# # Stick-breaking attention in layer 1: reordering the softplus and weight-split work on the scalar and vector engines, moving the rounding of the hi/lo split to the vector engine, reordering each head pair, and preloading an activation table

A Trainium2 kernel in raw Bass, reviewed for correctness before it was run.

## The reference

~~~python
import math
import jax
import jax.numpy as jnp
from jax import lax
import numpy as np
D_MODEL = 1024
BATCH = 1
SEQ = 512
DEPTH = 2
HEAD_DIM = 64
MLA_HEADS = 8
MLA_NOPE = 64
MLA_ROPE = 32
MLA_V = 64
MLA_Q_LORA = 384
MLA_KV_LORA = 256
ROPE_THETA = 10000.0
MOBA_HEADS = 8
MOBA_BLOCK = 256
MOBA_TOPK = 3
MOBA_QCHUNK = 32
SB_HEADS = 16
Q_BLOCK = 128
NUM_BUCKETS = 32
MAX_DISTANCE = 128
RMS_EPS = 1e-6
D_FF = -(-8 * D_MODEL // (3 * 256)) * 256
N_EVEN = (DEPTH + 1) // 2
N_ODD = DEPTH // 2
AB_IN = MLA_Q_LORA + MLA_KV_LORA + MLA_ROPE + 3 * MOBA_HEADS * HEAD_DIM
AB_OUT = MLA_HEADS * MLA_V + MOBA_HEADS * HEAD_DIM
SB_WIDTH = SB_HEADS * HEAD_DIM
kernel_name = 'hybrid_mla_moba_stickbreaking'
def rmsnorm(x, g):
    xf = x.astype(jnp.float32)
    y = xf * lax.rsqrt(jnp.mean(xf * xf, axis=-1, keepdims=True) + RMS_EPS)
    return (y * g.astype(jnp.float32)).astype(x.dtype)
def rope(x, pos):
    half = x.shape[-1] // 2
    inv_freq = ROPE_THETA ** (-jnp.arange(half, dtype=jnp.float32) / half)
    ang = pos.astype(jnp.float32)[:, None] * inv_freq[None, :]
    cos, sin = jnp.cos(ang), jnp.sin(ang)
    x1 = x[..., :half].astype(jnp.float32)
    x2 = x[..., half:].astype(jnp.float32)
    return jnp.concatenate([x1 * cos - x2 * sin, x1 * sin + x2 * cos], axis=-1).astype(x.dtype)
def t5_bucket(rel):
    max_exact = NUM_BUCKETS // 2
    rel = jnp.maximum(rel, 0)
    large = max_exact + (jnp.log(jnp.maximum(rel, max_exact).astype(jnp.float32) / max_exact)
                         / math.log(MAX_DISTANCE / max_exact) * (NUM_BUCKETS - max_exact)).astype(jnp.int32)
    large = jnp.minimum(large, NUM_BUCKETS - 1)
    return jnp.where(rel < max_exact, rel, large)
def mla_attention(c_q, c_kv, k_rope_in, q_norm_g, w_uq, kv_norm_g, w_ukv, pos):
    B, S, _ = c_q.shape
    q = jnp.einsum('bsr,rhd->bhsd', rmsnorm(c_q, q_norm_g),
                   w_uq.reshape(MLA_Q_LORA, MLA_HEADS, MLA_NOPE + MLA_ROPE))
    q_nope = q[..., :MLA_NOPE]
    q_rope = rope(q[..., MLA_NOPE:], pos)
    kv = jnp.einsum('bsr,rhd->bhsd', rmsnorm(c_kv, kv_norm_g),
                    w_ukv.reshape(MLA_KV_LORA, MLA_HEADS, MLA_NOPE + MLA_V))
    k_nope, v = kv[..., :MLA_NOPE], kv[..., MLA_NOPE:]
    k_rope = rope(k_rope_in, pos)
    scale = (MLA_NOPE + MLA_ROPE) ** -0.5
    n_blk = S // Q_BLOCK
    qn = q_nope.reshape(B, MLA_HEADS, n_blk, Q_BLOCK, MLA_NOPE).transpose(2, 0, 1, 3, 4)
    qr = q_rope.reshape(B, MLA_HEADS, n_blk, Q_BLOCK, MLA_ROPE).transpose(2, 0, 1, 3, 4)
    kpos = jnp.arange(S)
    def block(args):
        i, qn_b, qr_b = args
        logits = (jnp.einsum('bhqd,bhkd->bhqk', qn_b, k_nope)
                  + jnp.einsum('bhqd,bkd->bhqk', qr_b, k_rope)).astype(jnp.float32) * scale
        qpos = i * Q_BLOCK + jnp.arange(Q_BLOCK)
        logits = jnp.where(kpos[None, :] <= qpos[:, None], logits, -jnp.inf)
        p = jax.nn.softmax(logits, axis=-1).astype(v.dtype)
        return jnp.einsum('bhqk,bhkd->bhqd', p, v)
    out = lax.map(block, (jnp.arange(n_blk), qn, qr))
    return out.transpose(1, 0, 3, 2, 4).reshape(B, S, MLA_HEADS * MLA_V)
def moba_attention(q, k, v, rel_bias):
    B, H, S, d = q.shape
    nb = -(-S // MOBA_BLOCK)
    pad = nb * MOBA_BLOCK - S
    kp = jnp.pad(k, ((0, 0), (0, 0), (0, pad), (0, 0)))
    vp = jnp.pad(v, ((0, 0), (0, 0), (0, pad), (0, 0)))
    kb = kp.reshape(B, H, nb, MOBA_BLOCK, d)
    vb = vp.reshape(B, H, nb, MOBA_BLOCK, d)
    kbar = jnp.mean(kb.astype(jnp.float32), axis=3).astype(k.dtype)
    kk = min(MOBA_TOPK, max(nb - 1, 1))
    scale = d ** -0.5
    n_chunk = S // MOBA_QCHUNK
    qc_all = q.reshape(B, H, n_chunk, MOBA_QCHUNK, d).transpose(2, 0, 1, 3, 4)
    b_idx = jnp.arange(B)[:, None, None, None]
    h_idx = jnp.arange(H)[None, :, None, None]
    bias_t = rel_bias.T
    offs = jnp.arange(MOBA_BLOCK)
    def chunk(args):
        i, q_c = args
        qpos = i * MOBA_QCHUNK + jnp.arange(MOBA_QCHUNK)
        own = (i * MOBA_QCHUNK) // MOBA_BLOCK
        gate = jnp.einsum('bhqd,bhnd->bhqn', q_c, kbar).astype(jnp.float32)
        gate = jnp.where(jnp.arange(nb) < own, gate, -jnp.inf)
        _, idx = lax.top_k(gate, kk)
        valid = idx < own
        kg = kb[b_idx, h_idx, idx]
        vg = vb[b_idx, h_idx, idx]
        rel_sel = qpos[None, None, :, None, None] - (idx[..., None] * MOBA_BLOCK + offs)
        bias_sel = bias_t[h_idx[..., None], t5_bucket(rel_sel)].astype(jnp.float32)
        l_sel = jnp.einsum('bhqd,bhqknd->bhqkn', q_c, kg).astype(jnp.float32) * scale + bias_sel
        l_sel = jnp.where(valid[..., None], l_sel, -jnp.inf)
        k_own = lax.dynamic_slice_in_dim(kp, own * MOBA_BLOCK, MOBA_BLOCK, axis=2)
        v_own = lax.dynamic_slice_in_dim(vp, own * MOBA_BLOCK, MOBA_BLOCK, axis=2)
        rel_own = qpos[:, None] - (own * MOBA_BLOCK + offs)[None, :]
        bias_own = jnp.transpose(rel_bias[t5_bucket(rel_own)], (2, 0, 1)).astype(jnp.float32)
        l_own = jnp.einsum('bhqd,bhnd->bhqn', q_c, k_own).astype(jnp.float32) * scale + bias_own
        l_own = jnp.where(rel_own >= 0, l_own, -jnp.inf)
        logits = jnp.concatenate([l_sel.reshape(B, H, MOBA_QCHUNK, kk * MOBA_BLOCK), l_own], axis=-1)
        p = jax.nn.softmax(logits, axis=-1).astype(v.dtype)
        p_sel = p[..., :kk * MOBA_BLOCK].reshape(B, H, MOBA_QCHUNK, kk, MOBA_BLOCK)
        p_own = p[..., kk * MOBA_BLOCK:]
        return (jnp.einsum('bhqkn,bhqknd->bhqd', p_sel, vg)
                + jnp.einsum('bhqn,bhnd->bhqd', p_own, v_own))
    out = lax.map(chunk, (jnp.arange(n_chunk), qc_all))
    return out.transpose(1, 0, 3, 2, 4).reshape(B, S, H * d)
def stick_breaking_attention(q, k, v):
    B, H, S, d = q.shape
    scale = d ** -0.5
    n_blk = S // Q_BLOCK
    qb = q.reshape(B, H, n_blk, Q_BLOCK, d).transpose(2, 0, 1, 3, 4)
    kpos = jnp.arange(S)
    def block(args):
        i, q_b = args
        qpos = i * Q_BLOCK + jnp.arange(Q_BLOCK)
        strict = kpos[None, :] < qpos[:, None]
        z = jnp.einsum('bhqd,bhkd->bhqk', q_b, k).astype(jnp.float32) * scale
        log_beta = jax.nn.log_sigmoid(z)
        log_1m = jnp.where(strict, jax.nn.log_sigmoid(-z), 0.0)
        acc = lax.cumsum(log_1m, axis=3, reverse=True) - log_1m
        w = jnp.where(strict, jnp.exp(log_beta + acc), 0.0)
        return jnp.einsum('bhqk,bhkd->bhqd', w.astype(v.dtype), v)
    out = lax.map(block, (jnp.arange(n_blk), qb))
    return out.transpose(1, 0, 3, 2, 4).reshape(B, S, H * d)
def setup_inputs(seed: int = 0) -> dict:
    key = jax.random.key(seed)
    ks = jax.random.split(key, 17)
    def nrm(k, shape, fan_in):
        return jax.random.normal(k, shape, jnp.float32) * (fan_in ** -0.5)
    def gain(k, shape):
        return 1.0 + 0.05 * jax.random.normal(k, shape, jnp.float32)
    return {
        'x': jax.random.normal(ks[0], (BATCH, SEQ, D_MODEL), jnp.float32),
        'mix_pre_g': gain(ks[1], (DEPTH, D_MODEL)),
        'mix_post_g': gain(ks[2], (DEPTH, D_MODEL)),
        'ffn_pre_g': gain(ks[3], (DEPTH, D_MODEL)),
        'ffn_post_g': gain(ks[4], (DEPTH, D_MODEL)),
        'ab_w_in': nrm(ks[5], (N_EVEN, D_MODEL, AB_IN), D_MODEL),
        'mla_q_norm_g': gain(ks[6], (N_EVEN, MLA_Q_LORA)),
        'mla_w_uq': nrm(ks[7], (N_EVEN, MLA_Q_LORA, MLA_HEADS * (MLA_NOPE + MLA_ROPE)), MLA_Q_LORA),
        'mla_kv_norm_g': gain(ks[8], (N_EVEN, MLA_KV_LORA)),
        'mla_w_ukv': nrm(ks[9], (N_EVEN, MLA_KV_LORA, MLA_HEADS * (MLA_NOPE + MLA_V)), MLA_KV_LORA),
        'ab_w_out': nrm(ks[10], (N_EVEN, AB_OUT, D_MODEL), AB_OUT),
        'rel_bias': 0.5 * jax.random.normal(ks[11], (NUM_BUCKETS, MOBA_HEADS), jnp.float32),
        'sb_w_qkv': nrm(ks[12], (N_ODD, D_MODEL, 3 * SB_WIDTH), D_MODEL),
        'sb_w_out': nrm(ks[13], (N_ODD, SB_WIDTH, D_MODEL), SB_WIDTH),
        'ffn_w_gate_up': nrm(ks[14], (DEPTH, D_MODEL, 2 * D_FF), D_MODEL),
        'ffn_w_down': nrm(ks[15], (DEPTH, D_FF, D_MODEL), D_FF),
    }
def reference(x, mix_pre_g, mix_post_g, ffn_pre_g, ffn_post_g, ab_w_in, mla_q_norm_g, mla_w_uq,
              mla_kv_norm_g, mla_w_ukv, ab_w_out, rel_bias, sb_w_qkv, sb_w_out, ffn_w_gate_up, ffn_w_down):
    B, S, _ = x.shape
    pos = jnp.arange(S)
    o1 = MLA_Q_LORA
    o2 = o1 + MLA_KV_LORA
    o3 = o2 + MLA_ROPE
    h = x
    for layer in range(DEPTH):
        u = rmsnorm(h, mix_pre_g[layer])
        if layer % 2 == 0:
            e = layer // 2
            proj = u @ ab_w_in[e]
            mla_out = mla_attention(proj[..., :o1], proj[..., o1:o2], proj[..., o2:o3],
                                    mla_q_norm_g[e], mla_w_uq[e], mla_kv_norm_g[e], mla_w_ukv[e], pos)
            qkv = proj[..., o3:].reshape(B, S, 3, MOBA_HEADS, HEAD_DIM).transpose(2, 0, 3, 1, 4)
            moba_out = moba_attention(qkv[0], qkv[1], qkv[2], rel_bias)
            mixed = jnp.concatenate([mla_out, moba_out], axis=-1) @ ab_w_out[e]
        else:
            o = layer // 2
            qkv = (u @ sb_w_qkv[o]).reshape(B, S, 3, SB_HEADS, HEAD_DIM).transpose(2, 0, 3, 1, 4)
            mixed = stick_breaking_attention(qkv[0], qkv[1], qkv[2]) @ sb_w_out[o]
        h = h + rmsnorm(mixed, mix_post_g[layer])
        u = rmsnorm(h, ffn_pre_g[layer])
        gu = u @ ffn_w_gate_up[layer]
        f = (jax.nn.silu(gu[..., :D_FF]) * gu[..., D_FF:]) @ ffn_w_down[layer]
        h = h + rmsnorm(f, ffn_post_g[layer])
    return h
_drawn_inputs = setup_inputs
def setup_inputs(seed=0):
    import zlib
    import numpy as np
    out = dict(_drawn_inputs(seed))
    spreads = {}
    factors = {}
    for name, (base, spread) in spreads.items():
        noise = np.random.default_rng([zlib.crc32(name.encode()), seed]).standard_normal(out[name].shape)
        drawn = base * np.exp(spread * noise) if base else spread * noise
        out[name] = jnp.asarray(drawn.astype(out[name].dtype))
    for name, factor in factors.items():
        out[name] = (out[name] * factor).astype(out[name].dtype)
    return out
~~~

## The kernel before

This version passed the check below.

Parts that the change does not touch are left out, as marked.

~~~python
import math
from contextlib import ExitStack
import numpy as np
import concourse.bass as bass
from concourse import mybir
F32 = mybir.dt.float32
F32R = mybir.dt.float32r
BF16 = mybir.dt.bfloat16
ALU = mybir.AluOpType
ACT = mybir.ActivationFunctionType
P = 128
T = 512
TT = T // P
D = 1024
KD = D // P
FF = 2816
KF = FF // P
EPS = 1e-6
NEG = -1e30
HD = 64
ROPE = 32
QL, KVL = 384, 256
KQ, KKV = QL // P, KVL // P
MLA_QH = HD + ROPE
MLA_SCALE = float(MLA_QH) ** -0.5
SCALE = float(HD) ** -0.5
THETA = 10000.0
NBUCKET, MAXDIST = 32, 128
O1, O2, O3 = QL, QL + KVL, QL + KVL + ROPE
MLA_PAIRS, MOBA_PAIRS, SB_PAIRS = 4, 4, 8
NH0 = 2 * (MLA_PAIRS + MOBA_PAIRS)
NH1 = 2 * SB_PAIRS
ROW_AT = {3: 0, 2: 512, 0: 896, 1: 1024}
COL_AT = {0: 0, 1: 512, 3: 896, 2: 1024}
CW = 1280
NSLOT = 3
AHEAD = 2
CH_IN = 0
CH_MLA = CH_IN + 6
CH_MOBA = CH_MLA + 2 * MLA_PAIRS
# ... lines 41 to 43 left out
CH_SB = CH_DN0 + 3 * KD
# ... lines 45 to 47 left out
CH_END = CH_DN1 + 3 * KD
DN_PARTS = ((0, 8), (8, 7), (15, 7))
G_MIX_PRE, G_MIX_POST, G_FFN_PRE, G_FFN_POST, G_Q, G_KV, G_ROWS = 0, 16, 32, 48, 64, 67, 69
# ... lines 51 to 86 left out
def bass_hybrid_two_layers(nc, x, mix_pre_g, mix_post_g, ffn_pre_g, ffn_post_g, ab_w_in,
# ... lines 88 to 91 left out
    bias_t = nc.dram_tensor("bias_by_distance", [8, P, 640], F32, kind="Internal")
# ... lines 93 to 112 left out
    with ctx:
        def sem(name):
            return ctx.enter_context(nc.semaphore(name))
        def sb(stack, name, shape, dt=F32):
            return stack.enter_context(nc.sbuf_tensor(name, shape, dt))
        hT = sb(ctx, "residual", [P, KD, T])
        uh = sb(ctx, "u_hi", [P, KD, T], F32R)
        with ExitStack() as s:
            F = sb(s, "block_out", [P, KD, T])
# ... lines 122 to 199 left out
        ps = ctx.enter_context(nc.psum_tensor("banks", [P, 8, T], F32))
# ... lines 201 to 204 left out
        SC, PT, O_BANK, P_BANK = banks(0), banks(3), 6, 7
        ZB = [banks(0), banks(3)]
# ... lines 207 to 252 left out
        def ukv(c):
            p, j = (c - CH_MLA) // 2, (c - CH_MLA) % 2
            return (ukv_in[p % 2], 48 * (p // 2 + 1)) if 0 <= p < MLA_PAIRS and j == 1 else None
        def split_hi(act, c, also=None):
            if c.c0 >= CH_END:
                return
# ... lines 259 to 261 left out
            if c.c0 >= NSLOT:
                act.wait_ge(w_used, c.n - NSLOT + 1)
            act.activation(wh[:, c.slot, :], raw[:, c.slot, :], ACT.Copy).then_inc(w_hi, 1)
        def split_lo(dve, c):
            if c.c0 >= CH_END:
                return
# ... lines 268 to 283 left out
        def stat_pe(pe, k, b, adds=None):
            if adds is not None:
                pe.wait_ge(sq_added, adds)
                for t in range(TT):
                    last = nc.tensor.matmul(bank(b)[:, t:t + 1], acc[:, t * P:(t + 1) * P], ones[:, 0:1],
                                            start=True, stop=True)
                last.then_inc(st_sum, 1)
        def stat_pe_spread(pe, k, b):
            pe.wait_ge(st_diag, k + 1)
            nc.tensor.matmul(bank(b), ones[:, :], diag[:, :, :].rearrange("p t n -> p (t n)"),
                             start=True, stop=True).then_inc(st_bc, 1)
        def stat_act(act, k, src, width):
            if src is None:
                act.wait_ge(ssx_ready, TT)
                src = ssx[:, :]
            else:
                act.wait_ge(st_sum, k)
            act.activation(rms[:, :], src, ACT.Sqrt, bias=eps_t[:, 0:1], scale=1.0 / width).then_inc(st_rms, 1)
        def stat_dve(dve, k, b, dst):
            dve.wait_ge(st_rms, k + 1)
            nc.vector.reciprocal(rinv[:, :], rms[:, :]).then_inc(st_rinv, 1)
# ... lines 305 to 307 left out
            for t in range(TT):
                last = nc.vector.tensor_scalar(diag[:, t, :], ident[:, :], rinv[:, t:t + 1], None, ALU.mult)
            last.then_inc(st_diag, 1)
            dve.wait_ge(st_bc, k + 1)
            nc.vector.tensor_copy(dst[:, :], bank(b)).then_inc(st_r, 1)
        def square(act, src, n, k):
            if n == 0:
# ... lines 315 to 331 left out
        def f_pe(pe, chunks, fn, n, operands, f0, b):
# ... lines 333 to 336 left out
            for c, kt in chunks:
                pe.wait_ge(w_lo, c.n + 1)
                for k in range(kt):
# ... lines 340 to 343 left out
                    at += 1
                last.then_inc(w_used, 1)
        def f_act(act, last_chunk, b, n, first, k):
            act.wait_ge(w_used, last_chunk.n + 1)
            act.activation(F[:, n, :] if isinstance(n, int) else F[:, bass.ds(n, 1), :], bank(b), ACT.Copy)
            if first:
# ... lines 350 to 382 left out
        def res_dve_branch(dve, r, n, g_post):
            if n >= 2:
                dve.wait_ge(res_h, KD * r + n - 1)
            nc.vector.scalar_tensor_tensor(tf[:, n % 2, :], F[:, n, :], gains[:, g_post + n:g_post + n + 1],
                                           r_post[:, :], ALU.mult, ALU.mult).then_inc(res_t, 1)
        def res_dve(dve, r, k, g_post, g_pre):
            stat_dve(dve, k, 0, r_post)
            dve.wait_ge(st_r, k + 1)
            for n in range(KD + 1):
                if n < KD:
# ... lines 393 to 405 left out
        def res_pool(pool, r, k, more):
            for n in range(KD):
                pool.wait_ge(res_t, KD * r + n + 1)
                nc.gpsimd.tensor_tensor(hT[:, n, :], hT[:, n, :], tf[:, n % 2, :], ALU.add).then_inc(res_h, 1)
                if more and n > 1:
                    add_squares(pool, n - 1, k + 1)
# ... lines 412 to 426 left out
        def gu_pe(pe, ch, l, k):
            def tile(n0, i, k_outer=False):
                c, b = gu_chunk(ch, n0, i), 2 * (n0 % 3)
                for half in range(2):
# ... lines 431 to 435 left out
                    project(pe, bank(b + half), cc, KD, P, 0, P, uh, ul,
                            x_ready=(u_ready, KD * (2 * l + 1)) if n0 == 0 else None).then_inc(w_used, 1)
            def base_wait(l, n0, i, half):
                return 2 * KF * l + 2 * (n0 - 3) + half + 1 + i * 6
# ... lines 440 to 447 left out
        def gu_act(act, ch, l, k):
            def hi(n0, i):
                act.wait_ge(act_mul, KF * l + n0 + i * 3 + 1)
                o = hidh[:, n0, :] if isinstance(i, int) else hidh[:, bass.ds(i * 3 + n0, 1), :]
                act.activation(o, us[:, n0 % 3, :], ACT.Copy).then_inc(hid_hi, 1)
            def tile(n0, i, first=False):
                c = gu_chunk(ch, n0, i)
                split_hi(act, c.later(AHEAD))
# ... lines 456 to 477 left out
        def gu_dve(dve, ch, l, k):
            def lo(n0, i):
# ... lines 480 to 482 left out
                nc.vector.tensor_tensor(o, us[:, n0 % 3, :], h.bitcast(F32), ALU.subtract).then_inc(hid_lo, 1)
            def tile(n0, i, first=False):
                c, b = gu_chunk(ch, n0, i), n0 % 3
                split_lo(dve, c.later(AHEAD))
                if first:
                    split_lo(dve, c.later(AHEAD + 1))
                    stat_dve(dve, k, 6, r_pre)
                    dve.wait_ge(st_r, k + 1)
                dve.wait_ge(w_used, c.n + 1)
                nc.vector.tensor_tensor(gs[:, b, :], bank(2 * b), r_pre[:, :], ALU.mult).then_inc(gu_read, 1)
                if not first:
                    split_lo(dve, c.later(AHEAD + 1))
                dve.wait_ge(w_used, c.n + 2)
                nc.vector.tensor_tensor(us[:, b, :], bank(2 * b + 1), r_pre[:, :], ALU.mult).then_inc(gu_read, 1)
                if not first:
                    lo(n0 - 1, i)
# ... lines 499 to 505 left out
        DN_TURNS = (KD - 2) // 2
# ... lines 507 to 517 left out
        def dn_pe(pe, ch, fn, l):
            def operands(ready):
# ... lines 520 to 523 left out
                return at
            def tile(n0, i, first=False):
                f_pe(pe, dn_chunks(ch, n0, i), fn, n0 + i * 2, operands(first), 1, 6 + n0 % 2)
            tile(0, 0, True)
# ... lines 528 to 533 left out
        def dn_act(act, ch, k):
            def tile(n0, i, first=False):
                c = Chunk(ch + 3 * n0, i, 6)
                for j in range(3):
# ... lines 538 to 556 left out
        IN_TILES = [(0, P), (P, P), (2 * P, P), (O1, P), (O1 + P, P), (O2 - HD, MLA_QH)]
# ... lines 558 to 562 left out
        ROPE_ROWS = slice(HD, HD + ROPE)
# ... lines 564 to 580 left out
        def item_done(eng, it):
            if it[5]:
                eng.wait_ge(w_used, it[3] + 1)
            else:
                eng.wait_ge(pj_mm, inner_order[it[:3]] + 1)
        def head_of(it):
            return 2 * it[1] + it[2]
        def item_pe(pe, it):
# ... lines 589 to 608 left out
            else:
                mm = project(pe, b, c, KD, P, 0, P, uh, ul)
            mm.then_inc(w_used if last else pj_mm, 1)
        tf_of = {}
        for it in items:
# ... lines 614 to 629 left out
        def buffer_free(eng, it):
# ... lines 631 to 635 left out
            elif kind in ("bq", "bk"):
                eng.wait_ge(sc_done, 3 * 2 * max(p - 1, MLA_PAIRS))
            if kind == "vt" and p >= 2:
                eng.wait_ge(pv_done, 2 * (p - 1))
        def item_act(act, it):
# ... lines 641 to 648 left out
            if kind == "vt":
# ... lines 650 to 654 left out
                act.activation(a, src[:, :, 0, :], ACT.Copy)
                act.activation(b, src[:, :, 1, :], ACT.Copy).then_inc(pj_hi, 1)
                return
            (hi, _), rows = qk_dst(it)
            if kind == "mq":
                act.wait_ge(rp_done, head_of(it) + 2)
            else:
                act.wait_ge(pj_read, order[it[:3]] + 1)
            act.activation(hi, tf[rows, n_tf(it) % 2, :], ACT.Copy).then_inc(pj_hi, 1)
        def item_dve(dve, it):
            if it is None:
# ... lines 666 to 689 left out
            nc.vector.scalar_tensor_tensor(tf[rows, tb, :], bank(P_BANK)[rows, :], scale, r[rows, :],
                                           ALU.mult, ALU.mult).then_inc(pj_read, 1)
            if kind in ("mv", "bv"):
                return
# ... lines 694 to 696 left out
            dve.wait_ge(pj_hi, split_order[it[:3]] + 1)
            nc.vector.tensor_tensor(lo, tf[rows, tb, :], hi.bitcast(F32), ALU.subtract).then_inc(pj_lo, 1)
        def item_pool(pool, it):
            if it is not None and it[0] == "mq":
# ... lines 701 to 705 left out
        def scores_pe(pe, hh):
            p, e = hh // 2, hh % 2
            pe.wait_ge(pj_lo, 1 + max(lo_order[("mk", p, e)], lo_order[("mq", p, e)]) if p < MLA_PAIRS
                       else 1 + lo_order[("bk", p, 0)])
            if hh == 0:
# ... lines 711 to 723 left out
        def scores_dve(dve, hh):
# ... lines 725 to 741 left out
            dve.wait_ge(sc_read, hh + 1)
            nc.vector.tensor_scalar(nmx[:, :], mx[:, :], -1.0, None, ALU.mult).then_inc(mx_neg, 1)
        def exp_act(act, hh):
            act.wait_ge(mx_neg, hh + 1)
# ... lines 746 to 768 left out
        def probs_act(act, hh):
            act.wait_ge(pt_done, hh + 1)
            if hh:
                act.wait_ge(pv_done, hh)
            act.activation(pth[:, :], PT[:, 0:CW], ACT.Copy).then_inc(pt_hi, 1)
        def probs_dve(dve, hh):
            dve.wait_ge(pt_hi, hh + 1)
# ... lines 776 to 791 left out
        def o_act(act, p):
            act.wait_ge(pv_done, 2 * p + 2)
            act.activation(oh[p], bank(O_BANK), ACT.Copy).then_inc(o_hi, 1)
        def o_dve(dve, p):
            dve.wait_ge(o_hi, p + 1)
            nc.vector.tensor_tensor(ol[p], bank(O_BANK), oh[p].bitcast(F32), ALU.subtract).then_inc(o_lo, 1)
        def sb_item_pe(pe, p, par, j):
            first = isinstance(p, int) and p == 0 and j == 0
            if not first:
                pe.wait_ge(qj_read, p * 4 + j)
            if j < 3:
                c = sb_chunk(p, j)
                pe.wait_ge(w_lo, c.n + 1)
                x_ready = (u_ready, KD * 2) if first else None
                project(pe, bank(P_BANK), c, KD, P, 0, P, uh, ul, x_ready=x_ready).then_inc(w_used, 1)
            else:
                tb = tf_sb(par, 2)
                for t in range(TT):
                    mm = nc.tensor.transpose(bank(P_BANK)[:, t * P:(t + 1) * P], tf[:, tb, t * P:(t + 1) * P],
                                             ident[:, :])
                mm.then_inc(qj_mm, 1)
        def tf_sb(par, j):
            return (par * 3 + j) % 2
        def sb_chunk(p, j):
            c = Chunk(CH_SB + j)
            c.turn, c.n = c.turn + p, c.n + p * 3
            return c
        def sb_later(p, j, k):
            c = Chunk(CH_SB + j + k)
            c.turn, c.n = c.turn + p, c.n + p * 3
            return c
        def sb_item_act(act, p, par, j):
            if j < 3:
                split_hi(act, sb_later(p, j, AHEAD))
            if j == 2:
                return
            if j == 3:
                act.wait_ge(qj_mm, p + 1)
                if not isinstance(p, int) or p >= 2:
                    act.wait_ge(sv_done, 2 * p - 2)
                elif p == 0:
                    act.wait_ge(v1_ready, 1)
                src = bank(P_BANK).rearrange("p (t h n) -> p t h n", t=TT, h=2)
                a, b = v_views(sv[0], par)
                act.activation(a, src[:, :, 0, :], ACT.Copy)
                act.activation(b, src[:, :, 1, :], ACT.Copy).then_inc(qj_hi, 1)
                return
            act.wait_ge(qj_read, p * 4 + j + 1)
            if not isinstance(p, int) or p >= 2:
                act.wait_ge(z_done, 2 * p - 2)
            act.activation(sq[2 * j][:, par, :], tf[:, tf_sb(par, j), :], ACT.Copy).then_inc(qj_hi, 1)
        def sb_item_dve(dve, p, par, j, k_stat=None):
            if j < 3:
                split_lo(dve, sb_later(p, j, AHEAD))
                if k_stat is not None:
                    stat_dve(dve, k_stat, 0, r_pre)
                    dve.wait_ge(st_r, k_stat + 1)
                dve.wait_ge(w_used, sb_chunk(p, j).n + 1)
                if not (isinstance(p, int) and p == 0):
                    dve.wait_ge(qj_mm, p)
                nc.vector.scalar_tensor_tensor(tf[:, tf_sb(par, j), :], bank(P_BANK), -SCALE if j == 0 else 1.0,
                                               r_pre[:, :], ALU.mult, ALU.mult).then_inc(qj_read, 1)
                if j == 2:
                    return
                dve.wait_ge(qj_hi, p * 3 + j + 1)
                nc.vector.tensor_tensor(sq[2 * j + 1][:, par, :], tf[:, tf_sb(par, j), :],
                                        sq[2 * j][:, par, :].bitcast(F32), ALU.subtract).then_inc(qj_lo, 1)
                return
            dve.wait_ge(qj_hi, p * 3 + 3)
            src = bank(P_BANK).rearrange("p (t h n) -> p t h n", t=TT, h=2)
            for x in range(2):
                ins = nc.vector.tensor_tensor(v_views(sv[1], par)[x], src[:, :, x, :],
                                              v_views(sv[0], par)[x].bitcast(F32), ALU.subtract)
            ins.then_inc(qj_read, 1)
        def z_pe(pe, p, par, e, first=False):
            hh = p * 2 + e
            pe.wait_ge(qj_lo, p * 2 + 2)
            if not (isinstance(p, int) and hh < 2):
                pe.wait_ge(w_exp, hh - 1)
            rows = slice(HD * e, HD * e + HD)
            Z = ZB[e]
            for j in (0, 1, 3, 2):
                w, at = T - P * j, COL_AT[j]
                k = slice(j * P, (j + 1) * P)
                mm3(Z[:, at:at + w], sq[2][rows, par, k], sq[3][rows, par, k],
                    sq[0][rows, par, P * j:T], sq[1][rows, par, P * j:T], start=(j != 3), stop=False)
                mm = nc.tensor.matmul(Z[:, at:at + P], identb[:, :], big[:, :], start=False, stop=False,
                                      skip_group_check=True)
            mm.then_inc(z_done, 1)
        def z_dve_clamp(dve, p, e):
            dve.wait_ge(z_done, p * 2 + e + 1)
            if not (isinstance(p, int) and p * 2 + e == 0):
                dve.wait_ge(ns_lo, p * 2 + e)
            nc.vector.tensor_scalar(lsp[:, :], ZB[e][:, 0:CW], -40.0, None, ALU.max).then_inc(z_min, 1)
        def z_act(act, p, e):
            hh = p * 2 + e
            act.wait_ge(z_min, hh + 1)
            act.activation(lsp[:, :], lsp[:, :], ACT.Exp, scale=-1.0).then_inc(z_exp, 1)
            act.wait_ge(z_exp, hh + 1)
            act.activation(lsp[:, :], lsp[:, :], ACT.Ln, bias=1.0).then_inc(z_ln, 1)
        def z_dve(dve, p, e):
            hh = p * 2 + e
            dve.wait_ge(z_ln, hh + 1)
            nc.vector.scalar_tensor_tensor(lsp[:, :], lsp[:, :], -1.0, ZB[e][:, 0:CW], ALU.mult, ALU.min)\
                .then_inc(ns_f, 1)
        def ns_act(act, p, e, first=False):
            hh = p * 2 + e
            act.wait_ge(ns_f, hh + 1)
            if not first:
                act.wait_ge(c_done, hh)
            act.activation(nsh[:, :], lsp[:, :], ACT.Copy).then_inc(ns_hi, 1)
        def ns_dve(dve, p, e):
            dve.wait_ge(ns_hi, p * 2 + e + 1)
            nc.vector.tensor_tensor(nsl[:, :], lsp[:, :], nsh[:, :].bitcast(F32), ALU.subtract).then_inc(ns_lo, 1)
        def c_pe(pe, p, e):
            hh = p * 2 + e
            pe.wait_ge(ns_lo, hh + 1)
            Z = ZB[e]
            for j in range(TT):
                for jj in range(j, TT):
                    at, w = COL_AT[j] + (jj - j) * P, T - P * jj
                    lt = negtri if jj == j else negones
                    for n in (nsh, nsl):
                        mm = nc.tensor.matmul(Z[:, at:at + w], lt[:, :], n[:, COL_AT[jj]:COL_AT[jj] + w],
                                              start=False, stop=False, skip_group_check=True)
            mm.then_inc(c_done, 1)
        def w_act(act, p, e, first=False):
            hh = p * 2 + e
            act.wait_ge(c_done, hh + 1)
            if not first:
                act.wait_ge(sw_lo, hh)
            act.activation(wf[:, :], ZB[e][:, 0:CW], ACT.Exp, scale=-1.0).then_inc(w_exp, 1)
        def w_dve(dve, p, e, first=False):
            hh = p * 2 + e
            dve.wait_ge(w_exp, hh + 1)
            if not first:
                dve.wait_ge(sv_done, hh - 1)
            nc.vector.tensor_copy(swh[:, e, :], wf[:, :]).then_inc(sw_hi, 1)
        def w_pool(pool, p, e):
            pool.wait_ge(sw_hi, p * 2 + e + 1)
            nc.gpsimd.tensor_tensor(swl[:, e, :], wf[:, :], swh[:, e, :].bitcast(F32), ALU.subtract)\
                .then_inc(sw_lo, 1)
        def sb_pv_pe(pe, p, par, e):
            hh = p * 2 + e
            pe.wait_ge(sw_lo, hh + 1)
            if e == 0:
                pe.wait_ge(qj_read, p * 4 + 4)
                if not (isinstance(p, int) and p == 0):
                    pe.wait_ge(so_lo_s, p)
            values(bank(O_BANK), sv, par, e, swh[:, e, :], swl[:, e, :], 0).then_inc(sv_done, 1)
        def sb_o_act(act, p):
            act.wait_ge(sv_done, p * 2 + 2)
            o = soh[:, p, :] if isinstance(p, int) else soh[:, bass.ds(p, 1), :]
            act.activation(o, bank(O_BANK), ACT.Copy).then_inc(so_hi_s, 1)
        def sb_o_dve(dve, p):
            dve.wait_ge(so_hi_s, p + 1)
            h = soh[:, p, :] if isinstance(p, int) else soh[:, bass.ds(p, 1), :]
            o = sol[:, p, :] if isinstance(p, int) else sol[:, bass.ds(p, 1), :]
            nc.vector.tensor_tensor(o, bank(O_BANK), h.bitcast(F32), ALU.subtract).then_inc(so_lo_s, 1)
        def sb_pair_pe(pe, p, par, first=False, last=False):
            q = 1 - par
            if not last:
                sb_item_pe(pe, p + 1, q, 0)
            z_pe(pe, p, par, 1)
            c_pe(pe, p, 0)
            if not last:
                sb_item_pe(pe, p + 1, q, 1)
            if not first:
                sb_pv_pe(pe, p - 1, q, 1)
            if not last:
                sb_item_pe(pe, p + 1, q, 2)
                z_pe(pe, p + 1, q, 0)
            c_pe(pe, p, 1)
            if not last:
                sb_item_pe(pe, p + 1, q, 3)
            sb_pv_pe(pe, p, par, 0)
        def sb_pair_act(act, p, par, first=False, last=False):
            q = 1 - par
            if not last:
                sb_item_act(act, p + 1, q, 0)
            z_act(act, p, 1)
            ns_act(act, p, 1)
            w_act(act, p, 0, first)
            if not last:
                sb_item_act(act, p + 1, q, 1)
            if not first:
                sb_o_act(act, p - 1)
            if not last:
                sb_item_act(act, p + 1, q, 2)
                z_act(act, p + 1, 0)
                ns_act(act, p + 1, 0)
            w_act(act, p, 1)
            if not last:
                sb_item_act(act, p + 1, q, 3)
        def sb_pair_dve(dve, p, par, first=False, last=False):
            q = 1 - par
            if not last:
                sb_item_dve(dve, p + 1, q, 0)
            z_dve_clamp(dve, p, 1)
            z_dve(dve, p, 1)
            ns_dve(dve, p, 1)
            if not last:
                sb_item_dve(dve, p + 1, q, 1)
            w_dve(dve, p, 0, first)
            if not first:
                sb_o_dve(dve, p - 1)
            if not last:
                sb_item_dve(dve, p + 1, q, 2)
                z_dve_clamp(dve, p + 1, 0)
                z_dve(dve, p + 1, 0)
                ns_dve(dve, p + 1, 0)
                sb_item_dve(dve, p + 1, q, 3)
            w_dve(dve, p, 1, first)
        def sb_turns(eng, pair):
            pair(eng, 0, 0, first=True)
            with eng.Fori(0, (SB_PAIRS - 2) // 2) as i:
                pair(eng, i * 2 + 1, 1)
                pair(eng, i * 2 + 2, 0)
            pair(eng, SB_PAIRS - 1, 1, last=True)
        block = ctx.enter_context(nc.Block())
        @block.sync
        def _(sp):
            for v, (g, r0, n) in enumerate(((mix_pre_g, G_MIX_PRE, 16), (mix_post_g, G_MIX_POST, 16),
                                            (ffn_pre_g, G_FFN_PRE, 16), (ffn_post_g, G_FFN_POST, 16),
                                            (mla_q_norm_g, G_Q, KQ), (mla_kv_norm_g, G_KV, KKV))):
                sp.dma_start(graw[r0:r0 + n, :], g.rearrange("l (k p) -> (l k) p", p=P)).then_inc(gains_in, 16)
            for t in range(TT):
                sp.dma_start(xt[:, t, :], x[0, t * P:(t + 1) * P, :]).then_inc(x_in[t], 16)
            for n, (at, cols) in enumerate(IN_TILES):
                load(sp, Chunk(CH_IN + n), ab_w_in[0][:, at:at + cols], KD, cols, P)
                if n == 2:
                    sp.dma_start(hot[:, :], onehot_d).then_inc(bias_in_sbuf, 16)
                    sp.dma_start(rb[0:NBUCKET, :], rel_bias).then_inc(bias_in_sbuf, 16)
            sp.wait_ge(brow_sb, 1)
            sp.dma_start(bias_t.ap(), brow[:, :].unsqueeze(1).to_broadcast([8, P, 640])).then_inc(brow_out, 16)
            sp.wait_ge(brow_out, 16)
# ... lines 1028 to 1061 left out
        def _(pool):
# ... lines 1063 to 1115 left out
            res_pool(pool, 1, N_POST_F0, True)
            def pair(pool, p, par, first=False, last=False):
                w_pool(pool, p, 0)
                w_pool(pool, p, 1)
# ... lines 1120 to 1126 left out
        def _(act):
# ... lines 1128 to 1130 left out
            for k in range(KD):
                act.wait_ge(h_ready, k + 1)
                act.activation(uh[:, k, :], hT[:, k, :], ACT.Copy, scale=gains[:, k:k + 1]).then_inc(uh_ready, 1)
                if k % 2:
                    t = k // 2
# ... lines 1136 to 1142 left out
            act.activation(identb[:, :], ident[:, :], ACT.Copy)
            act.activation(big[:, :], tri_f[:, :], ACT.Copy, scale=-NEG).then_inc(tri_r_ready, 1)
            stat_act(act, N_X, None, D)
            for n in range(len(IN_TILES)):
# ... lines 1147 to 1152 left out
                if n == 0:
                    act.wait_ge(brow_out, 16)
                act.activation(hi[:, m, :], tf[:, n % 2, :], ACT.Copy,
                               scale=gains[:, lat_gain[n]:lat_gain[n] + 1]).then_inc(lat_hi, 1)
                square(act, tf[:, n % 2, :], first, k)
            act.wait_ge(rp_done, 1)
            for b in range(3):
                ins = act.activation(mq[2][ROPE_ROWS, b, :], tf[ROPE_ROWS, 1, :], ACT.Copy)
            ins.then_inc(kr_hi, 1)
            stat_act(act, N_CQ, bank(6)[:, 0:TT], QL)
            stat_act(act, N_CKV, bank(6)[:, 0:TT], KVL)
            for it in groups[0]:
                item_act(act, it)
            exp_act(act, 0)
            for hh in range(NH0):
                a, b, c = slots_of_step(hh)
                item_act(act, a)
                probs_act(act, hh)
                item_act(act, b)
                if hh + 1 < NH0:
                    exp_act(act, hh + 1)
                item_act(act, c)
                if hh % 2:
                    o_act(act, hh // 2)
            out_act(act, CH_OUT0, N_POST_A0)
            stat_act(act, N_POST_A0, bank(0)[:, 0:TT], D)
            res_act(act, 0, N_POST_A0, G_FFN_PRE)
            gu_act(act, CH_GU0, 0, N_FFN0)
            dn_act(act, CH_DN0, N_POST_F0)
            stat_act(act, N_POST_F0, bank(0)[:, 0:TT], D)
            res_act(act, 1, N_POST_F0, G_MIX_PRE + KD)
            act.wait_ge(res_h, 2 * KD)
            stat_act(act, N_SB, bank(0)[:, 0:TT], D)
            for j in range(4):
                sb_item_act(act, 0, 0, j)
            z_act(act, 0, 0)
            ns_act(act, 0, 0, True)
            sb_turns(act, sb_pair_act)
            sb_o_act(act, SB_PAIRS - 1)
            out_act(act, CH_OUT1, N_POST_A1)
            stat_act(act, N_POST_A1, bank(0)[:, 0:TT], D)
            res_act(act, 2, N_POST_A1, G_FFN_PRE + KD)
            gu_act(act, CH_GU1, 1, N_FFN1)
            dn_act(act, CH_DN1, N_POST_F1)
            stat_act(act, N_POST_F1, bank(0)[:, 0:TT], D)
            for n in range(KD):
                act.wait_ge(y_tr, n + 1)
                act.activation(ot[:, n, :], bank(n), ACT.Copy).then_inc(y_sb, 1)
        @block.vector
        def _(dve):
            dve.wait_ge(gains_tr, 1)
            nc.vector.tensor_copy(gains[:, :], bank(7)[:, 0:G_ROWS]).then_inc(gains_ready, 1)
            dve.wait_ge(gains_ready, 1)
            for k in range(KD + 1):
                if k < KD:
                    dve.wait_ge(x_tr, k + 1)
                    nc.vector.tensor_copy(hT[:, k, :], bank(k)).then_inc(h_ready, 1)
                if k:
                    m = k - 1
                    dve.wait_ge(uh_ready, m + 1)
                    nc.vector.scalar_tensor_tensor(ul[:, m, :], hT[:, m, :], gains[:, m:m + 1],
                                                   uh[:, m, :].bitcast(F32), ALU.mult, ALU.subtract)\
                        .then_inc(u_ready, 1)
                if k == 2:
                    for n in range(AHEAD):
                        split_lo(dve, Chunk(n))
            split_lo(dve, Chunk(AHEAD))
            dve.wait_ge(brow_mm, 1)
            nc.vector.tensor_copy(brow[:, 0:T], bank(6)[0:8, :])
            nc.vector.tensor_copy(brow[:, T:640], bank(7)[0:8, 0:640 - T]).then_inc(brow_sb, 1)
            stat_dve(dve, N_X, 5, r_pre)
            dve.wait_ge(st_r, 1)
            for n in range(len(IN_TILES)):
                if n:
                    split_lo(dve, Chunk(CH_IN + n + AHEAD))
                dve.wait_ge(w_used, CH_IN + n + 1)
                rows = slice(0, P) if n < 5 else ROPE_ROWS
                if 2 <= n:
                    m = n - 2
                    k, j = lat_norm[m]
                    dve.wait_ge(sq_ready, SQ0[k] + j + 1)
                nc.vector.tensor_tensor(tf[rows, n % 2, :], bank(n)[rows, :], r_pre[rows, :], ALU.mult)\
                    .then_inc(in_scaled, 1)
                if n < 5:
                    hi, lo, m = lat_dst[n]
                    dve.wait_ge(lat_hi, n + 1)
                    nc.vector.scalar_tensor_tensor(lo[:, m, :], tf[:, n % 2, :],
                                                   gains[:, lat_gain[n]:lat_gain[n] + 1],
                                                   hi[:, m, :].bitcast(F32), ALU.mult, ALU.subtract)\
                        .then_inc(lat_ready, 1)
            dve.wait_ge(tables_in, 16)
            rope_rows_dve(dve, 1, 0, (in_scaled, 6))
            dve.wait_ge(kr_hi, 1)
            for b in range(3):
                ins = nc.vector.tensor_tensor(mq[3][ROPE_ROWS, b, :], tf[ROPE_ROWS, 1, :],
                                              mq[2][ROPE_ROWS, b, :].bitcast(F32), ALU.subtract)
            ins.then_inc(kr_lo, 1)
            stat_dve(dve, N_CQ, 6, r_q)
            stat_dve(dve, N_CKV, 6, r_kv)
            dve.wait_ge(st_r, 3)
            for it in groups[0]:
                item_dve(dve, it)
            scores_dve(dve, 0)
            den_dve(dve, 0)
            for hh in range(NH0):
                a, b, c = slots_of_step(hh)
                item_dve(dve, a)
                probs_dve(dve, hh)
                item_dve(dve, b)
                if hh + 1 < NH0:
                    scores_dve(dve, hh + 1)
                    den_dve(dve, hh + 1)
                item_dve(dve, c)
                if hh % 2:
                    o_dve(dve, hh // 2)
            out_dve(dve, CH_OUT0)
            res_dve(dve, 0, N_POST_A0, G_MIX_POST, G_FFN_PRE)
            gu_dve(dve, CH_GU0, 0, N_FFN0)
            dn_dve(dve, CH_DN0)
            res_dve(dve, 1, N_POST_F0, G_FFN_POST, G_MIX_PRE + KD)
            for j in range(4):
                sb_item_dve(dve, 0, 0, j, N_SB if j == 0 else None)
            z_dve_clamp(dve, 0, 0)
            z_dve(dve, 0, 0)
            ns_dve(dve, 0, 0)
            sb_turns(dve, sb_pair_dve)
            sb_o_dve(dve, SB_PAIRS - 1)
            out_dve(dve, CH_OUT1)
            res_dve(dve, 2, N_POST_A1, G_MIX_POST + KD, G_FFN_PRE + KD)
            gu_dve(dve, CH_GU1, 1, N_FFN1)
            dn_dve(dve, CH_DN1)
            res_dve(dve, 3, N_POST_F1, G_FFN_POST + KD, None)
        @block.tensor
        def _(pe):
            pe.wait_ge(consts_ready, 1)
            pe.wait_ge(gains_in, 16 * 6)
            nc.tensor.transpose(bank(7)[:, 0:G_ROWS], graw[:, :], ident[0:G_ROWS, 0:G_ROWS]).then_inc(gains_tr, 1)
            for k in range(KD):
                if k == KD - 1:
                    pe.wait_ge(gains_ready, 1)
                for t in range(TT):
                    if k == 0:
                        pe.wait_ge(x_in[t], 16)
                    mm = nc.tensor.transpose(bank(k)[:, t * P:(t + 1) * P], xt[:, t, k * P:(k + 1) * P], ident[:, :])
                mm.then_inc(x_tr, 1)
            for n, (_, cols) in enumerate(IN_TILES):
                c = Chunk(CH_IN + n)
                pe.wait_ge(w_lo, c.n + 1)
                project(pe, bank(n)[0:cols, :], c, KD, P, 0, cols, uh, ul,
                        x_ready=(u_ready, 0) if n == 0 else None).then_inc(w_used, 1)
                if n == 0:
                    pe.wait_ge(bias_in_sbuf, 32)
                    nc.tensor.matmul(bank(6)[0:8, :], rb[:, :], hot[:, 0:T], start=True, stop=True)
                    nc.tensor.matmul(bank(7)[0:8, 0:640 - T], rb[:, :], hot[:, T:640], start=True, stop=True)\
                        .then_inc(brow_mm, 1)
                    stat_pe_spread(pe, N_X, 5)
                if n == 4:
                    pe.wait_ge(brow_sb, 1)
                    pe.wait_ge(st_r, 1)
                    stat_pe(pe, N_CQ, 6, AD0[N_CKV])
            stat_pe_spread(pe, N_CQ, 6)
            pe.wait_ge(st_r, N_CQ + 1)
            stat_pe(pe, N_CKV, 6, AD0[N_CKV + 1])
            stat_pe_spread(pe, N_CKV, 6)
# ... lines 1317 to 1352 left out
            stat_pe_spread(pe, N_POST_F1, 0)
            pe.wait_ge(st_r, N_POST_F1 + 1)
            for n in range(KD):
                pe.wait_ge(res_h, 3 * KD + n + 1)
# ... lines 1357 to 1359 left out
_INS = ['x', 'mix_pre_g', 'mix_post_g', 'ffn_pre_g', 'ffn_post_g', 'ab_w_in', 'mla_q_norm_g', 'mla_w_uq',
        'mla_kv_norm_g', 'mla_w_ukv', 'ab_w_out', 'rel_bias', 'sb_w_qkv', 'sb_w_out', 'ffn_w_gate_up', 'ffn_w_down']
_OUTS = [((1, T, D), 'float32')]
def kernel(**inputs):
# ... lines 1364 to 1369 left out
    for name in _INS:
        a = _np.ascontiguousarray(inputs[name])
        arrays[f"in_{name}_dram"] = a
        args.append(nc.dram_tensor(f"in_{name}_dram", a.shape, _mybir.dt.from_np(a.dtype), kind="ExternalInput").ap())
    for i, (shape, dtype) in enumerate(_OUTS):
        dt = _mybir.dt.from_np(_np.dtype(dtype))
        args.append(nc.dram_tensor(f"out_{i}_dram", shape, dt, kind="ExternalOutput").ap())
# ... lines 1377 to 1381 left out
~~~

## The change

The change shortens the per-head chain of stick-breaking attention by balancing the scalar and vector engines. The scalar engine takes `Exp` straight from the score banks, and the vector engine clamps the exponential at 1e17 in SBUF instead of clamping the scores first. The rounding of the log terms into `nsh` moves to the vector engine. Weight splits, projection scaling and the q/k/v items become separate helpers so that each engine's list can be interleaved more tightly, and one explicit table load puts a single set in place for `Exp` and `Ln`.

~~~diff
--- before.py
+++ after.py
@@ -819,13 +819,13 @@
         def sb_later(p, j, k):
             c = Chunk(CH_SB + j + k)
             c.turn, c.n = c.turn + p, c.n + p * 3
             return c
+        def sb_split_act(act, p, j):
+            split_hi(act, sb_later(p, j, AHEAD))
+        def sb_split_dve(dve, p, j):
+            split_lo(dve, sb_later(p, j, AHEAD))
         def sb_item_act(act, p, par, j):
-            if j < 3:
-                split_hi(act, sb_later(p, j, AHEAD))
-            if j == 2:
-                return
             if j == 3:
                 act.wait_ge(qj_mm, p + 1)
                 if not isinstance(p, int) or p >= 2:
                     act.wait_ge(sv_done, 2 * p - 2)
@@ -839,21 +839,16 @@
             act.wait_ge(qj_read, p * 4 + j + 1)
             if not isinstance(p, int) or p >= 2:
                 act.wait_ge(z_done, 2 * p - 2)
             act.activation(sq[2 * j][:, par, :], tf[:, tf_sb(par, j), :], ACT.Copy).then_inc(qj_hi, 1)
-        def sb_item_dve(dve, p, par, j, k_stat=None):
-            if j < 3:
-                split_lo(dve, sb_later(p, j, AHEAD))
-                if k_stat is not None:
-                    stat_dve(dve, k_stat, 0, r_pre)
-                    dve.wait_ge(st_r, k_stat + 1)
-                dve.wait_ge(w_used, sb_chunk(p, j).n + 1)
-                if not (isinstance(p, int) and p == 0):
-                    dve.wait_ge(qj_mm, p)
-                nc.vector.scalar_tensor_tensor(tf[:, tf_sb(par, j), :], bank(P_BANK), -SCALE if j == 0 else 1.0,
-                                               r_pre[:, :], ALU.mult, ALU.mult).then_inc(qj_read, 1)
-                if j == 2:
-                    return
+        def sb_scale(dve, p, par, j):
+            dve.wait_ge(w_used, sb_chunk(p, j).n + 1)
+            if not (isinstance(p, int) and p == 0):
+                dve.wait_ge(qj_mm, p)
+            nc.vector.scalar_tensor_tensor(tf[:, tf_sb(par, j), :], bank(P_BANK), -SCALE if j == 0 else 1.0,
+                                           r_pre[:, :], ALU.mult, ALU.mult).then_inc(qj_read, 1)
+        def sb_item_dve(dve, p, par, j):
+            if j < 2:
                 dve.wait_ge(qj_hi, p * 3 + j + 1)
                 nc.vector.tensor_tensor(sq[2 * j + 1][:, par, :], tf[:, tf_sb(par, j), :],
                                         sq[2 * j][:, par, :].bitcast(F32), ALU.subtract).then_inc(qj_lo, 1)
                 return
@@ -877,31 +872,32 @@
                     sq[0][rows, par, P * j:T], sq[1][rows, par, P * j:T], start=(j != 3), stop=False)
                 mm = nc.tensor.matmul(Z[:, at:at + P], identb[:, :], big[:, :], start=False, stop=False,
                                       skip_group_check=True)
             mm.then_inc(z_done, 1)
+        def z_act_exp(act, p, e):
+            hh = p * 2 + e
+            act.wait_ge(z_done, hh + 1)
+            if not (isinstance(p, int) and hh == 0):
+                act.wait_ge(ns_lo, hh)
+            act.activation(lsp[:, :], ZB[e][:, 0:CW], ACT.Exp, scale=-1.0).then_inc(z_exp, 1)
         def z_dve_clamp(dve, p, e):
-            dve.wait_ge(z_done, p * 2 + e + 1)
-            if not (isinstance(p, int) and p * 2 + e == 0):
-                dve.wait_ge(ns_lo, p * 2 + e)
-            nc.vector.tensor_scalar(lsp[:, :], ZB[e][:, 0:CW], -40.0, None, ALU.max).then_inc(z_min, 1)
-        def z_act(act, p, e):
-            hh = p * 2 + e
-            act.wait_ge(z_min, hh + 1)
-            act.activation(lsp[:, :], lsp[:, :], ACT.Exp, scale=-1.0).then_inc(z_exp, 1)
-            act.wait_ge(z_exp, hh + 1)
+            dve.wait_ge(z_exp, p * 2 + e + 1)
+            nc.vector.tensor_scalar(lsp[:, :], lsp[:, :], 1e17, None, ALU.min).then_inc(z_min, 1)
+        def z_act_ln(act, p, e):
+            act.wait_ge(z_min, p * 2 + e + 1)
             act.activation(lsp[:, :], lsp[:, :], ACT.Ln, bias=1.0).then_inc(z_ln, 1)
         def z_dve(dve, p, e):
             hh = p * 2 + e
             dve.wait_ge(z_ln, hh + 1)
             nc.vector.scalar_tensor_tensor(lsp[:, :], lsp[:, :], -1.0, ZB[e][:, 0:CW], ALU.mult, ALU.min)\
                 .then_inc(ns_f, 1)
-        def ns_act(act, p, e, first=False):
+        def ns_dve_hi(dve, p, e, first=False):
             hh = p * 2 + e
-            act.wait_ge(ns_f, hh + 1)
+            dve.wait_ge(ns_f, hh + 1)
             if not first:
-                act.wait_ge(c_done, hh)
-            act.activation(nsh[:, :], lsp[:, :], ACT.Copy).then_inc(ns_hi, 1)
-        def ns_dve(dve, p, e):
+                dve.wait_ge(c_done, hh)
+            nc.vector.tensor_copy(nsh[:, :], lsp[:, :]).then_inc(ns_hi, 1)
+        def ns_dve_lo(dve, p, e):
             dve.wait_ge(ns_hi, p * 2 + e + 1)
             nc.vector.tensor_tensor(nsl[:, :], lsp[:, :], nsh[:, :].bitcast(F32), ALU.subtract).then_inc(ns_lo, 1)
         def c_pe(pe, p, e):
             hh = p * 2 + e
@@ -967,41 +963,49 @@
             sb_pv_pe(pe, p, par, 0)
         def sb_pair_act(act, p, par, first=False, last=False):
             q = 1 - par
             if not last:
+                sb_split_act(act, p + 1, 0)
                 sb_item_act(act, p + 1, q, 0)
-            z_act(act, p, 1)
-            ns_act(act, p, 1)
+            z_act_exp(act, p, 1)
+            z_act_ln(act, p, 1)
             w_act(act, p, 0, first)
             if not last:
+                sb_split_act(act, p + 1, 1)
                 sb_item_act(act, p + 1, q, 1)
             if not first:
                 sb_o_act(act, p - 1)
             if not last:
-                sb_item_act(act, p + 1, q, 2)
-                z_act(act, p + 1, 0)
-                ns_act(act, p + 1, 0)
+                sb_split_act(act, p + 1, 2)
+                z_act_exp(act, p + 1, 0)
+                z_act_ln(act, p + 1, 0)
+                sb_item_act(act, p + 1, q, 3)
             w_act(act, p, 1)
-            if not last:
-                sb_item_act(act, p + 1, q, 3)
         def sb_pair_dve(dve, p, par, first=False, last=False):
             q = 1 - par
             if not last:
+                sb_split_dve(dve, p + 1, 0)
+                sb_scale(dve, p + 1, q, 0)
                 sb_item_dve(dve, p + 1, q, 0)
             z_dve_clamp(dve, p, 1)
             z_dve(dve, p, 1)
-            ns_dve(dve, p, 1)
+            ns_dve_hi(dve, p, 1)
+            w_dve(dve, p, 0, first)
+            ns_dve_lo(dve, p, 1)
             if not last:
+                sb_scale(dve, p + 1, q, 1)
                 sb_item_dve(dve, p + 1, q, 1)
-            w_dve(dve, p, 0, first)
             if not first:
                 sb_o_dve(dve, p - 1)
             if not last:
-                sb_item_dve(dve, p + 1, q, 2)
+                sb_split_dve(dve, p + 1, 1)
+                sb_split_dve(dve, p + 1, 2)
+                sb_scale(dve, p + 1, q, 2)
                 z_dve_clamp(dve, p + 1, 0)
+                sb_item_dve(dve, p + 1, q, 3)
                 z_dve(dve, p + 1, 0)
-                ns_dve(dve, p + 1, 0)
-                sb_item_dve(dve, p + 1, q, 3)
+                ns_dve_hi(dve, p + 1, 0)
+                ns_dve_lo(dve, p + 1, 0)
             w_dve(dve, p, 1, first)
         def sb_turns(eng, pair):
             pair(eng, 0, 0, first=True)
             with eng.Fori(0, (SB_PAIRS - 2) // 2) as i:
@@ -1183,11 +1187,16 @@
             res_act(act, 1, N_POST_F0, G_MIX_PRE + KD)
             act.wait_ge(res_h, 2 * KD)
             stat_act(act, N_SB, bank(0)[:, 0:TT], D)
             for j in range(4):
-                sb_item_act(act, 0, 0, j)
-            z_act(act, 0, 0)
-            ns_act(act, 0, 0, True)
+                if j < 3:
+                    sb_split_act(act, 0, j)
+                if j != 2:
+                    sb_item_act(act, 0, 0, j)
+            act.add_instruction(mybir.InstLoadActFuncSet(name=nc.get_next_instruction_name(), act_func_set_id=6,
+                                                         engine=mybir.EngineType.Activation))
+            z_act_exp(act, 0, 0)
+            z_act_ln(act, 0, 0)
             sb_turns(act, sb_pair_act)
             sb_o_act(act, SB_PAIRS - 1)
             out_act(act, CH_OUT1, N_POST_A1)
             stat_act(act, N_POST_A1, bank(0)[:, 0:TT], D)
@@ -1269,13 +1278,21 @@
             res_dve(dve, 0, N_POST_A0, G_MIX_POST, G_FFN_PRE)
             gu_dve(dve, CH_GU0, 0, N_FFN0)
             dn_dve(dve, CH_DN0)
             res_dve(dve, 1, N_POST_F0, G_FFN_POST, G_MIX_PRE + KD)
-            for j in range(4):
-                sb_item_dve(dve, 0, 0, j, N_SB if j == 0 else None)
+            for j in range(3):
+                sb_split_dve(dve, 0, j)
+                if j == 0:
+                    stat_dve(dve, N_SB, 0, r_pre)
+                    dve.wait_ge(st_r, N_SB + 1)
+                sb_scale(dve, 0, 0, j)
+                if j < 2:
+                    sb_item_dve(dve, 0, 0, j)
+            sb_item_dve(dve, 0, 0, 3)
             z_dve_clamp(dve, 0, 0)
             z_dve(dve, 0, 0)
-            ns_dve(dve, 0, 0)
+            ns_dve_hi(dve, 0, 0, True)
+            ns_dve_lo(dve, 0, 0)
             sb_turns(dve, sb_pair_dve)
             sb_o_dve(dve, SB_PAIRS - 1)
             out_dve(dve, CH_OUT1)
             res_dve(dve, 2, N_POST_A1, G_MIX_POST + KD, G_FFN_PRE + KD)
~~~

## The check

The check is the build for the chip, then a run in the instruction-level simulator with its race detector on. The run must end, and the outputs must be finite and agree with the reference within bounds. The ways it can end:

A. it passes
B. a data race: two accesses to the same memory (SBUF, PSUM or DRAM) that nothing orders, a PSUM bank conflict among them
C. a semaphore race: a wait that different increments can meet, or an increment or clear that is not ordered with a wait and can change what the wait sees
D. deadlock or hang: instructions wait on each other for ever, whether the build finds the cycle, the simulator stops, or the run times out
E. NaN or inf turns up in an output or on the way
F. wrong values: finite, but they differ from the reference by more than the check allows
G. a read of memory that was never written or still holds another tile's data, or an access out of bounds
H. the build refuses the kernel: no space, an operand or instruction that the hardware rules do not allow, or a check of the builder such as low-precision accumulation
I. the chip stops the program with an error

## The review, before the run

Notation: hh = 2p+e. The PE order is unchanged.

**`lsp`.** ACT now writes it first. `z_act_exp` waits `z_done` hh+1 and `ns_lo` hh, so the last readers of the previous head, `ns_dve_hi` and `ns_dve_lo`, have finished. The chain is then `z_exp` → DVE min → `z_min` → ACT `Ln` → `z_ln` → DVE `z_dve` → `ns_f` → `ns_hi` → `ns_lo`. Every step has a wait, including same-engine ones. Safe.

**`nsh`/`nsl`.** `ns_dve_hi` waits `c_done` hh, so `c_pe` of the previous head has read both. `ns_dve_lo` follows on the same engine. Only head 0 skips the wait. Safe.

**Score banks.** `ZB[0]` is banks 0–2 and `ZB[1]` is 3–5. ACT's new read of `ZB[e]` ends before `z_exp`. `z_dve` reads it after `z_ln`, `c_pe` writes after `ns_lo`, and the next `z_pe` waits `w_exp`. When ACT runs `w_act(p,0)` on banks 0–2, DVE's `z_dve(p,1)` is on banks 3–5. No bank is shared. The four blocks of widths 512, 384, 128 and 256 fill all 1280 columns, so nothing unwritten is read.

**`P_BANK`, `tf`, `sq`, `sv`.** `qj_read` still rises 4 per pair (three `sb_scale`, one item 3), `qj_hi` 3, `qj_lo` 2. The `tf` slot alternates 0,1,0,1. Slot reuse after item 2 is held by `qj_mm`, and after items 0 and 1 by `qj_hi`. `sv` is held by `sv_done >= 2p-2`, `sq` by `z_done >= 2p-2`.

**`wf`, `swh`.** `w_dve(p,0)` now sits between `ns_dve_hi` and `ns_dve_lo`. It needs `w_exp` 2p+1 and `sv_done` 2p-1. `w_act(p,0)` needs `c_done` 2p+1, which rests on the earlier `ns_lo` 2p+1 and not on the delayed 2p+2. No cycle.

**Deadlock in the second half of a pair.**
- `z_act_exp(p+1,0)` needs `z_done` 2p+3; PE needs `qj_lo` 2p+4 and `w_exp` 2p+1, both already produced.
- `z_act_ln(p+1,0)` needs DVE's clamp. That sits behind two splits whose ACT halves are already issued, and behind `sb_scale(p+1,2)`, which is fed by PE item 2.
- `sb_item_act(p+1,3)` now precedes `w_act(p,1)`. It needs `qj_mm` p+2; PE reaches that after `c_pe(p,1)` (`ns_lo` 2p+2) and `qj_read` 4p+7. Neither needs `w_act(p,1)`.
- DVE item 3 sits after the clamp and before `z_dve`. ACT reaches its half after `Ln`, which the clamp released.

The last pair and pair 0 drop only the guarded calls.

**Weight slots.** Split (p+1,1) makes chunk 3p+6 and needs `w_used` 3p+4. Split (p+1,2) makes 3p+7 and needs 3p+5. PE items (p+1,0) and (p+1,1) supply these, each before the split that needs it. The DVE half comes later than it did, but before item (p+2,0) needs it. Chunk order on both engines is unchanged.

**Numerics.** Z holds −z, and masked entries are about 1e30, giving exp 0, ln 1 = 0, min(0, 1e30) = 0. A large z is capped at ln(1e17) ≈ 39.1, and `min` with Z then restores −z. Normalised inputs keep z far below fp32 overflow. `tensor_copy` into a rounded fp32 tile is already used for `swh`.

**Least trusted.** `mybir.InstLoadActFuncSet(... act_func_set_id=6 ...)` is added by hand. The constructor's fields, whether id 6 holds both `Exp` and `Ln`, and how the automatic table-load placement treats it cannot be read from the code shown. The Trainium skill (ScalarE: Activation LUTs) says a combined exp and ln set exists, that copies are in every set, and that the back end normally places a load before an activation that needs one. That makes the instruction look like a harmless hint, with a build refusal the main residual risk.

A 82%, B 3%, C 1%, D 3%, E 1%, F 3%, G 1%, H 5%, I 1%.

Forecast: A

## The result

The version passed the check.

## Why

The build accepted the kernel, the run ended, and the outputs agreed. The waits below account for that. With hh = 2p+e, semaphore values are completed increments.

**One `lsp`, two engines.** ACT now writes first, in `z_act_exp`. Its wait `act.wait_ge(ns_lo, hh)` holds it until `ns_dve_lo` of the previous head has read `lsp`. After that the chain alternates `z_exp`, `z_min`, `z_ln`, `ns_f`, `ns_hi`, `ns_lo`, with a wait at each handover, including the same-engine ones on DVE. The small slip would be to keep only the `z_done` wait. `z_pe(p,1)` waits for `qj_lo` 2p+2 and `w_exp` 2p, and neither implies that `ns_dve_lo(p,0)` has finished. In every pair but the last, ACT's item 0 of the next pair stands ahead and waits for `qj_read` 4p+5, which DVE gives after `ns_dve_lo(p,0)`. In the last pair no such item stands ahead, so `Exp` could overwrite values still being read. Not run.

**Score banks.** `z_act_exp` reads `ZB[e]` before `z_exp`, and `z_dve` reads it after `z_ln`. `c_pe` adds into it only after `ns_lo` hh+1. The next `z_pe` on those banks waits for `w_exp`. Work on the other head uses the other three banks.

**`nsh` and `nsl`.** `dve.wait_ge(c_done, hh)` in `ns_dve_hi` keeps the previous `c_pe` ahead of the overwrite. `ns_dve_lo` follows it on DVE.

**`w_dve(p, 0)` inside the split.** On ACT, `w_act(p,0)` stands after `z_act_ln(p,1)`. On DVE, `w_dve(p,0)` stands after `z_dve_clamp(p,1)`. The clamp therefore releases `Ln` first, and `w_exp` 2p+1 can follow. `w_act(p,0)` itself needs `c_done` 2p+1, which rests on `ns_lo` 2p+1 from the preceding pair, or for pair 0 from the code before the pairs. If `w_dve(p,0)` stood above the clamp, DVE would wait for `w_exp` 2p+1, while ACT, still at `z_act_ln(p,1)`, waited for `z_min` 2p+2 from the clamp below it. That would be a deadlock. Not run.

**Item 3 of the next pair.** ACT runs `z_act_exp(p+1,0)`, `z_act_ln(p+1,0)`, then item 3. DVE runs the clamp, item 3, then `z_dve(p+1,0)`. DVE's item 3 waits for `qj_hi` 3p+6 from ACT's item 3, which stands behind `Ln`. `Ln` needs the clamp, and the clamp comes earlier on DVE. With DVE's item 3 above the clamp, each engine would wait for the other. Not run. ACT's item 3 also needs `qj_mm` p+2, which PE gives after `c_pe(p,1)`. That needs `ns_lo` 2p+2, already produced, and not `w_act(p,1)`, which now comes later.

**Delayed weight splits.** DVE's splits (p+1,1) and (p+1,2) make chunks 3p+6 and 3p+7, counted from `CH_SB`. PE items (p+1,1) and (p+1,2) need chunks 3p+4 and 3p+5. Those come from splits (p,2) and (p+1,0), which are earlier on DVE.

**Numbers.** Z holds −z. The cap `1e17` limits the log to about 39.1, and `ALU.min` with Z then takes −z for larger z. In exact arithmetic, without overflow or the cap, −softplus(z) is never above −z, so the min changes nothing beyond rounding and table error. Masked columns, about 1e30, give `Exp` = 0 and `Ln` = 0.

**Not settled.** The pass shows that the build and the simulator accept `InstLoadActFuncSet` with `act_func_set_id=6`. It does not show which functions that set holds, or whether the load changes any result or only time. The helpers left out above, among them the weight loads, are taken to be sound because the earlier version passed and the change leaves them alone.

## On a chip

The Trainium skill (ScalarE: Activation LUTs) says that a function missing from the active table set gives wrong values without a fault, and that the back end normally places the load itself. Nothing shown says how that placement treats the hand-added load of set 6, or whether the simulator models table sets. The speed gain is likewise unmeasured here.

## The review in hindsight

The forecast was right. The deciding step was to follow the second half of a pair on three engines at once: "DVE item 3 sits after the clamp and before `z_dve`. ACT reaches its half after `Ln`, which the clamp released." That closed the most fragile reordering. The check that `w_act(p,0)` rests on the earlier `ns_lo` 2p+1 covered most of the other one; it did not spell out that ACT reaches `w_act(p,0)` behind `z_act_ln(p,1)`, which the clamp earlier on DVE releases.

The review also named the table load as the least trusted place and left it with a small build risk, which suited what could be read. The review ordered PE against ACT's new bank read within one head. One gap is that PE's work on the other head was not set against it: `z_act_exp(p+1,0)` on banks 0 to 2 can overlap `c_pe(p,1)` on banks 3 to 5. The stated bank ranges make that safe, but for work on two heads at once the review spelled out only the ACT and DVE pairing.

## What to carry to other kernels

When work moves between in-order engines, write each engine's new list beside the others and check, for every wait, that the increment it needs does not stand on its own engine behind a wait that depends on this one. For a buffer whose first writer changes engine, carry the "last reader finished" wait over to the new writer, as `ns_lo` was carried to `z_act_exp`. When a clamp moves to the other side of a nonlinear function, check the capped range, the masked values and the later step that restores the exact result.
